# A change to a kernel

A Trainium2 kernel in Tile for eight cores. Each change is traced through the code before it is run; then its result is given, and at the end why.

## The inputs

From the reference program:

~~~python
D_MODEL = 1024
BATCH = 1
SEQ = 512
DEPTH = 1
DEC_BATCH = 1
DEC_SEQ = 512
PAST_LEN = 128
HEAD_DIM = 64
MIX_WIDTH = D_MODEL
A_WIDTH = MIX_WIDTH // 2
B_WIDTH = MIX_WIDTH - A_WIDTH
A_HEADS = A_WIDTH // HEAD_DIM
A_KV_HEADS = A_HEADS // 4
A_GROUP = A_HEADS // A_KV_HEADS
B_HEADS = B_WIDTH // HEAD_DIM
Q_BLOCK = 128
GRID_W = 64
WIN_ROWS = 8
WIN_COLS = 16
ROPE_THETA = 10000.0
ROPE_AXIS_DIM = HEAD_DIM // 2
D_FF = 4 * D_MODEL
EPS = 1e-6
IN_COLS = A_WIDTH + 2 * A_KV_HEADS * HEAD_DIM + 3 * B_WIDTH
kernel_name = "hybrid_gqa_axialrope_natten_encoder"
_drawn_inputs = setup_float32
def setup_float32(seed: int = 0) -> dict:
    key = jax.random.key(0)
    ks = jax.random.split(key, 16)
    f32 = jnp.float32
    def gain(k, shape):
        return (1.0 + 0.02 * jax.random.normal(k, shape)).astype(f32)
    def weight(k, shape, fan_in):
        return (jax.random.normal(k, shape) * fan_in ** -0.5).astype(f32)
    return {
        "x_prompt": jax.random.normal(ks[0], (BATCH, SEQ, D_MODEL), f32),
        "x_sample": jax.random.normal(ks[1], (DEC_BATCH, DEC_SEQ, D_MODEL), f32),
        "norm_attn_g": gain(ks[2], (DEPTH, D_MODEL)),
        "w_in": weight(ks[3], (DEPTH, D_MODEL, IN_COLS), D_MODEL),
        "q_norm_g": gain(ks[4], (DEPTH, HEAD_DIM)),
        "k_norm_g": gain(ks[5], (DEPTH, HEAD_DIM)),
        "nat_rel_bias": (0.1 * jax.random.normal(ks[6], (DEPTH, B_HEADS, 2 * WIN_ROWS - 1, 2 * WIN_COLS - 1))).astype(f32),
        "out_norm_a_g": gain(ks[7], (DEPTH, A_WIDTH)),
        "out_norm_b_g": gain(ks[8], (DEPTH, B_WIDTH)),
        "w_out": weight(ks[9], (DEPTH, MIX_WIDTH, D_MODEL), MIX_WIDTH),
        "norm_mlp_g": gain(ks[10], (DEPTH, D_MODEL)),
        "w_up": weight(ks[11], (DEPTH, D_MODEL, D_FF), D_MODEL),
        "w_down": weight(ks[12], (DEPTH, D_FF, D_MODEL), D_FF),
        "final_norm_g": gain(ks[13], (D_MODEL,)),
    }
def setup_float32(seed=0):
    import zlib
    import numpy as np
    out = dict(_drawn_inputs(seed))
    spreads = {}
    factors = {'q_norm_g': 5.538,
     'k_norm_g': 4.674,
     'out_norm_a_g': 5.317,
     'out_norm_b_g': 5.513,
     'norm_mlp_g': 3.856,
     'final_norm_g': 2.729}
    for name, (base, spread) in spreads.items():
        noise = np.random.default_rng([zlib.crc32(name.encode()), seed]).standard_normal(out[name].shape)
        drawn = base * np.exp(spread * noise) if base else spread * noise
        out[name] = __import__('jax').numpy.asarray(drawn.astype(out[name].dtype))
    for name, factor in factors.items():
        out[name] = (out[name] * factor).astype(out[name].dtype)
    return out
def setup_inputs():
    return {k: jnp.asarray(v).astype(jnp.bfloat16) for k, v in setup_float32(0).items()}
~~~

## The kernel

This version passes the check below.

~~~python
from contextlib import ExitStack
import numpy as np
import concourse.bass as bass
from concourse import mybir
BF = mybir.dt.bfloat16
FH = mybir.dt.float16
F32 = mybir.dt.float32
ACTF = mybir.ActivationFunctionType
OP = mybir.AluOpType
AX = mybir.AxisListType
EPS = 1e-6
BIG = 1e30
GROUPS = [list(range(8))]
def input_shard_spec():
    eight = ("core_a", "core_b", "hbm")
    return {
        "nat_rel_bias": (None, eight, None, None),
        "w_up": (None, None, eight),
        "w_down": (None, eight, None),
    }
def _tables():
    p = np.arange(128)
    pos = np.zeros((128, 4, 2))
    for j in range(4):
        n = j * 128 + p
        pos[:, j, 0] = (n % 64) // 8
        pos[:, j, 1] = (n // 64) * 8 + n % 8
    fr = 10000.0 ** (-np.arange(16, dtype=np.float32) / 16)
    ang = pos[:, :, :, None] * fr
    cos = np.concatenate([np.cos(ang)] * 2, axis=2).reshape(128, 4, 64)
    sin = np.concatenate([-np.sin(ang), np.sin(ang)], axis=2).reshape(128, 4, 64)
    ident = np.eye(128)
    rev = ident[::-1]
    same = (p[:, None] // 4 == p[None, :] // 4) / 1024
    q = 127 - p
    qc = (q // 64) * 8 + q % 8
    delta = np.arange(32)[None, :] - qc[:, None] - 8
    ok = (delta >= -8) & (delta <= 7)
    mask = np.where(ok, 0.0, -1.0)[:, None, :].repeat(8, axis=1).reshape(128, 256)
    a = np.concatenate([ident, cos.reshape(128, 256), sin.reshape(128, 256), mask, rev, same], axis=1)
    return np.ascontiguousarray(a.astype(np.float16))
def kernel(tc, ins, outs):
    nc = tc.nc
    T, V, S, G, SP = nc.tensor, nc.vector, nc.scalar, nc.gpsimd, nc.sync
    consts = nc.inline_tensor(_tables(), name="consts")
    relpad = nc.dram_tensor("relpad", [1, 512], BF)
    relexp = nc.dram_tensor("relexp", [16, 15, 32], BF)
    zeros = nc.inline_tensor(np.zeros((1, 64), np.uint16), name="zeros")[:, :].bitcast(BF)
    with (tc.sbuf_pool(name="sb", bufs=1) as sb, tc.sbuf_pool(name="wk", bufs=2) as wk,
          tc.psum_pool(name="ps", bufs=4) as psp):
        def ps(shape, dt=F32, tag="mm"):
            return psp.tile(shape, dt, tag=tag, name="ps_" + tag)
        def t(shape, dt, name):
            return sb.tile(shape, dt, name=name)
        hT = [t([128, 8, 8, 64], BF, f"hT{s}") for s in range(2)]
        rsT = t([8, 2, 128], F32, "rsT")
        xgT = [t([128, 8, 8, 64], BF, f"xgT{s}") for s in range(2)]
        Y = [t([128, 2, 4, 64], BF, f"Y{s}") for s in range(2)]
        pieces = (((0, 2), (2, 2)), ((0, 2), (2, 1), (3, 1)))
        mo = [[t([128, 8, 256], BF, f"mo{s}{h}") for h in range(2)] for s in range(2)]
        go = [[t([128, 8, 256], BF, f"go{s}{h}") for h in range(2)] for s in range(2)]
        def rows(s, i):
            b, n = pieces[s][i]
            return b // 2, slice(b % 2 * 64, b % 2 * 64 + 64 * n)
        cst = t([128, 256 * 3 + 128 * 3], FH, "cst")
        gin_b = t([128, 8], BF, "gin_b")
        graw = t([128, 2, 64], BF, "graw")
        x = t([128, 1024], BF, "x")
        w = t([128, 8, 3, 2, 64], BF, "w")
        trev = t([128, 8, 32], BF, "trev")
        wo = t([128, 8, 1024], BF, "wo")
        wu = t([128, 8, 512], BF, "wu")
        wd = t([128, 4, 1024], BF, "wd")
        go_b = t([128, 8], BF, "go_b")
        gm_b = t([128, 8], BF, "gm_b")
        gf = t([128, 256], BF, "gf")
        win = ins["w_in"][0].rearrange("(p kb) c -> p kb c", kb=8)
        SP.dma_start(out=cst[:], in_=consts[:, :])
        G.dma_start(out=graw[:, 0], in_=bass.AP(ins["q_norm_g"], 0, [[0, 128], [1, 64]]))
        G.dma_start(out=graw[:, 1], in_=bass.AP(ins["k_norm_g"], 0, [[0, 128], [1, 64]]))
        G.dma_start(out=gin_b[:], in_=ins["norm_attn_g"].rearrange("o (p kb) -> p (o kb)", kb=8))
        pid = nc.partition_id()
        for s, nm in ((0, "x_prompt"), (1, "x_sample")):
            src = ins[nm].rearrange("o (r c) f -> (o r) c f", r=8)[:, bass.ds(pid * 8, 8), :]
            (S if s else SP).dma_start(out=x[s * 64:(s + 1) * 64, :], in_=src)
        S.preload_act_table_set("natural_log_exp_and_others")
        def load_w(cols):
            for m, b, lo, width in cols:
                idx = pid // 4 if width == 128 else pid
                SP.dma_start(out=w[:, :, m, b, :], in_=win[:, :, lo:lo + width][:, :, bass.ds(idx * 64, 64)])
        load_w(((0, 0, 0, 512), (1, 0, 512, 128), (0, 1, 768, 512), (1, 1, 1280, 512)))
        G.dma_start(out=relpad[:, 0:8], in_=zeros[:, 0:8])
        G.dma_start(out=relpad[:, 473:512], in_=zeros[:, 0:39])
        G.dma_start(out=relpad[:, 8:473], in_=ins["nat_rel_bias"].rearrange("o h a b -> (o h) (a b)"))
        def late_loads(after):
            for tile, src in ((wo[:, 0:4, :], ins["w_out"][0, 0:512, :].rearrange("(r dh) o -> r dh o", dh=4)),
                              (wo[:, 4:8, :], ins["w_out"][0, 512:1024, :].rearrange("(r dh) o -> r dh o", dh=4)),
                              (wu[:], ins["w_up"][0].rearrange("(kb p) c -> p kb c", p=128))):
                G.tensor_copy(out=tile[0:1, 0, 0:1], in_=after)
                SP.dma_start(out=tile, in_=src)
            for m, nm in ((0, "out_norm_a_g"), (1, "out_norm_b_g")):
                G.dma_start(out=go_b[:, m * 4:m * 4 + 4], in_=ins[nm].rearrange("o (r dh) -> r (o dh)", dh=4))
            G.dma_start(out=gm_b[:], in_=ins["norm_mlp_g"].rearrange("o (kb p) -> p (o kb)", p=128), allow_slow_non_contiguous=True)
            G.dma_start(out=gf[:], in_=bass.AP(ins["final_norm_g"], 0, [[0, 32], [256, 4], [1, 256]]))
        gqk = t([128, 2, 2, 2, 16], BF, "gqk")
        def const_tile(val, name):
            c = t([128, 1], F32, name)
            V.memset(c[:], val)
            return c
        eps = const_tile(EPS, "eps")
        zero = const_tile(0.0, "zero")
        ones = t([128, 128], BF, "ones")
        V.memset(ones[:], 1.0 / 512)
        warm = t([128, 512], BF, "warm")
        V.memset(warm[:], 0.0)
        identb = t([128, 128], BF, "identb")
        identh = cst[:, 0:128]
        identf = t([128, 128], F32, "identf")
        cosc = cst[:, 128:384].rearrange("p (j d) -> p j d", j=4)
        sinc = cst[:, 384:640].rearrange("p (j d) -> p j d", j=4)
        revb = t([128, 128], BF, "revb")
        same = t([128, 128], F32, "same")
        mask = t([128, 256], F32, "mask")
        tabC = t([128, 4, 2, 64], FH, "tabC")
        tabS = t([128, 4, 2, 64], FH, "tabS")
        kz = [[t([128, 512], FH, f"kz{m}{s}") for s in range(2)] for m in range(2)]
        bias_e = t([128, 2, 2, 8, 8], BF, "bias_e")
        def rstd(out, ss, scale=1.0, r_=None):
            S.activation(out, ss, ACTF.Ln, bias=eps[r_ or slice(0, ss.shape[0])], scale=scale)
            S.activation(out, out, ACTF.Exp, bias=zero[r_ or slice(0, ss.shape[0])], scale=-0.5)
        cc_ctx = tc.collective(replica_groups=GROUPS, sems=30,
                               shared_outs=[a[:] for a in hT + [rsT] + xgT + Y + mo[0] + mo[1] + go[0] + go[1]])
        with cc_ctx as cc:
            sems = iter(cc.sems)
            def send(out, in_, **kw):
                sem = next(sems)
                inc = cc.remote_dma_broadcast_einops(out, in_, remote_sem=sem, **kw)
                cc.wait_inc(sem, inc, acquire=[out])
            junk = t([128, 1024], BF, "junk")
            ss0 = t([128, 1], F32, "ss0")
            rs0 = t([128, 1], F32, "rs0")
            rsmine = t([1, 2, 2, 64], F32, "rsmine")
            hmine = t([128, 8, 2, 64], BF, "hmine")
            wf = t([128, 8, 3, 2, 64], FH, "wf")
            xT = t([128, 8, 128], BF, "xT")
            bias_s = t([128, 8, 32], BF, "bias_s")
            ginq = t([128, 8], BF, "ginq")
            E = mybir.EngineType
            order = ExitStack()
            order.enter_context(tc.manual_schedule(engines={E.PE, E.DVE, E.Activation, E.SP, E.Pool}))
            if True:
                V.tensor_copy(out=identb[:], in_=identh)
                V.tensor_copy(out=identf[:], in_=identh)
                def warmup(n):
                    wps = ps([128, 512])
                    for _ in range(n):
                        T.matmul(wps[:], lhsT=warm[:, 0:128], rhs=warm[:], start=True, stop=True)
                def fold(cols):
                    for m, b in cols:
                        src = w[:, :, m, b, :]
                        g_ = ginq if (m, b) == (0, 1) else gin_b
                        if m < 2 and b == 0:
                            for h in range(2):
                                V.tensor_tensor(out=wf[:, :, m, 0, h * 32:h * 32 + 32].rearrange("p k (a f) -> p k a f", a=2),
                                                in0=src.rearrange("p k (a h f) -> p k h a f", a=2, h=2)[:, :, h],
                                                in1=g_[:].unsqueeze(2).unsqueeze(3).to_broadcast([128, 8, 2, 16]), op=OP.mult)
                        else:
                            (G if m == 2 else V).tensor_tensor(out=wf[:, :, m, b, :], in0=src, in1=g_[:].unsqueeze(2).to_broadcast([128, 8, 64]), op=OP.mult)
                V.tensor_scalar(ginq[:], gin_b[:], 0.125, None, OP.mult)
                warmup(8)
                tps = ps([128, 8, 128], BF, "ax")
                for kb in range(8):
                    T.transpose(tps[:, kb, :], x[:, kb::8], identb[:])
                for kh in range(2):
                    o_ = hmine[:, kh * 4:kh * 4 + 4].rearrange("p k s t -> p (k s t)")
                    i_ = tps[:, kh * 4:kh * 4 + 4, :].rearrange("p k t -> p (k t)")
                    if kh:
                        S.copy(o_, i_)
                    else:
                        V.tensor_copy(out=o_, in_=i_)
                S.activation(junk[:], x[:], ACTF.Square, accum_out=ss0[:])
                for kh in range(2):
                    send(hT[0][:, kh * 4:kh * 4 + 4], hmine[:, kh * 4:kh * 4 + 4, 0, :], repeat="R p k t -> S p k R t")
                rstd(rs0[:], ss0[:], 1.0 / 1024)
                fold(((0, 0), (1, 0), (0, 1), (1, 1)))
                xps = ps([128, 8, 128], BF, "ax")
                for kb in range(8):
                    T.transpose(xps[:, kb, :], x[:, kb * 128:kb * 128 + 128], identb[:])
                for kh in range(2):
                    S.copy(xT[:, kh * 4:kh * 4 + 4], xps[:, kh * 4:kh * 4 + 4])
                warmup(6)
                rps = ps([1, 128], F32, "ax")
                T.matmul(rps[:], lhsT=rs0[:], rhs=identf[:], start=True, stop=True)
                V.tensor_copy(out=rsmine[:], in_=rps[:].rearrange("p (s t) -> p s t", s=2).unsqueeze(2).to_broadcast([1, 2, 2, 64]))
                V.tensor_copy(out=w[0:1, 0, 2, :, 0:1], in_=rsmine[:, :, 0, 0:1])
                load_w(((2, 0, 640, 128), (2, 1, 1792, 512)))
                send(rsT[:], rsmine[:].rearrange("p s d t -> p s (d t)"), repeat="R p s t -> S (R p) s t")
                for kh in range(2):
                    send(hT[1][:, kh * 4:kh * 4 + 4], hmine[:, kh * 4:kh * 4 + 4, 1, :], repeat="R p k t -> S p k R t")
                G.dma_start(out=relexp[:, :, :], in_=bass.AP(relpad, 0, [[1, 16], [31, 15], [1, 32]]))
                for m in range(2):
                    for s in range(2):
                        G.memset(kz[m][s][(1 - m) * 64:(2 - m) * 64, :], 0.0)
                G.memset(bias_e[:], -BIG)
                for m in range(2):
                    V.tensor_scalar(gqk[:, m], graw[:, m].rearrange("p (a h f) -> p h a f", a=2, h=2), 1.0 if m else 0.125, None, OP.mult)
                    gg = gqk[:, m].rearrange("p h a f -> p (h a f)")
                    V.tensor_tensor(out=tabC[:, :, m, :], in0=cosc,
                                    in1=gg.unsqueeze(1).to_broadcast([128, 4, 64]), op=OP.mult)
                    for h in range(2):
                        V.tensor_tensor(out=tabS[:, :, m, h * 32:h * 32 + 32],
                                        in0=sinc[:, :, h * 32:h * 32 + 32],
                                        in1=gg[:, 32 - h * 32:64 - h * 32].unsqueeze(1).to_broadcast([128, 4, 32]), op=OP.mult)
                V.tensor_copy(out=revb[:], in_=cst[:, 896:1024])
                V.tensor_copy(out=same[:], in_=cst[:, 1024:1152])
                V.tensor_scalar(mask[:], cst[:, 640:896], BIG, None, OP.mult)
            for i2 in range(2):
                SP.dma_start(out=trev[i2 * 64:(i2 + 1) * 64], in_=bass.AP(relexp, 8 * 480 * i2, [[32, 8], [480, 8], [1, 256]]))
            late_loads(hT[0][0:1, 4, 0, 0:1])
            yt = [[t([128, 4, 64], BF, f"yt{s}{a}") for a in range(2)] for s in range(2)]
            yT = [[t([64, 512], BF, f"yT{s}{a}") for a in range(2)] for s in range(2)]
            qk = [t([128, 4, 2, 2, 64], FH, f"qk{s}") for s in range(2)]
            vv = [t([128, 4, 2, 66], BF, f"vv{s}") for s in range(2)]
            for s in range(2):
                G.memset(vv[s][:, :, :, 64:66], 1.0)
            qT = [t([128, 512], FH, f"qT{s}") for s in range(2)]
            qTe = [t([128, 2, 64], FH, f"qTe{s}") for s in range(2)]
            rsc = t([128, 2, 4], F32, "rsc")
            def run(g, n=100):
                for _ in range(n):
                    if next(g, 1) == 1:
                        return False
                return True
            pj = {}
            def part(s, j, lo, hi, c0, c1):
                if (s, j) not in pj:
                    pj[s, j] = ps([128, 512])
                for kb in range(lo, hi):
                    T.matmul(pj[s, j][:, c0:c1], lhsT=hT[s][:, kb, 2 * j:2 * j + 2, :].rearrange("p R t -> p (R t)"),
                             rhs=wf[:, kb].rearrange("p a b d -> p (a b d)")[:, c0:c1], start=kb == 0, stop=kb == 7)
            def evac_qk(s, j):
                S.activation(qk[s][:, j].rearrange("p a b d -> p (a b d)"), pj[s, j][:, 0:256], ACTF.Copy, scale=rsc[:, s, j:j + 1])
            def project0():
                for j in range(4):
                    part(0, j, 0, 4, 0, 256)
                rp = ps([128, 2, 8], F32, "ax")
                for s in range(2):
                    T.matmul(rp[:, s, :], lhsT=rsT[:, s, :], rhs=identf[0:8, 0:8], start=True, stop=True)
                for o in range(2):
                    V.tensor_copy(out=rsc[o * 64:o * 64 + 64], in_=rp[o * 64:o * 64 + 64, :, o::2])
                for j in range(4):
                    part(0, j, 4, 8, 0, 256)
                    evac_qk(0, j)
                yield
            def project1():
                for j in range(4):
                    part(1, j, 0, 4, 0, 256)
                    if j == 3:
                        yield
                    part(1, j, 4, 8, 0, 256)
                    yield
                    evac_qk(1, j)
                    yield
            def project_v(s):
                def proj(p, j):
                    for kb in range(8):
                        T.matmul(p.rearrange("p a d -> p (a d)"), lhsT=hT[s][:, kb, 2 * j:2 * j + 2, :].rearrange("p R t -> p (R t)"),
                                 rhs=wf[:, kb, 2].rearrange("p b d -> p (b d)"), start=kb == 0, stop=kb == 7)
                def evac(p, j):
                    S.activation(vv[s][:, j, :, 0:64], p, ACTF.Copy, scale=rsc[:, s, j:j + 1])
                if s:
                    p = ps([128, 4, 2, 64])
                    for j in range(4):
                        proj(p[:, j], j)
                        yield
                    for j in range(4):
                        evac(p[:, j], j)
                        if j == 1:
                            yield
                else:
                    for j in (0, 2):
                        p = ps([128, 2, 2, 64], F32, "ax")
                        for i in range(2):
                            proj(p[:, i], j + i)
                            if i == 0:
                                yield
                        if j:
                            yield
                            V.tensor_tensor(out=vv[0][:, 2:4, :, 0:64], in0=p[:], in1=rsc[:, 0, 2:4].unsqueeze(2).unsqueeze(3).to_broadcast([128, 2, 2, 64]), op=OP.mult)
                        else:
                            for i in range(2):
                                evac(p[:, i], i)
                        yield
                    return
                yield
            def rope(s):
                e = G if s else V
                h = []
                for jp in range(2):
                    js = slice(2 * jp, 2 * jp + 2)
                    xa = qk[s][:, js, :, 0, :]
                    sq = wk.tile([128, 2, 2, 64], BF, name="sq")
                    t1 = wk.tile([128, 2, 2, 64], FH, name="t1")
                    t2 = wk.tile([128, 2, 2, 64], FH, name="t2")
                    rr = wk.tile([128, 2, 2], F32, name="rr")
                    h.append((xa, sq, t1, t2, rr))
                    e.tensor_tensor(out=sq[:], in0=xa, in1=xa, op=OP.mult)
                    if not s:
                        V.tensor_reduce(out=rr[:], in_=sq[:], axis=AX.X, op=OP.add)
                        rstd(rr[:], rr[:], 1.0 / 64)
                    e.tensor_tensor(out=t1[:], in0=xa, in1=tabC[:, js], op=OP.mult)
                    for hf in range(2):
                        (G if jp else e).tensor_tensor(out=t2[:, :, :, hf * 32:hf * 32 + 32], in0=xa[:, :, :, 32 - hf * 32:64 - hf * 32],
                                        in1=tabS[:, js, :, hf * 32:hf * 32 + 32], op=OP.mult)
                    if s:
                        yield
                if s:
                    rr2 = wk.tile([128, 2, 2, 2], F32, name="rr2", bufs=1)
                    for i in range(2):
                        V.tensor_reduce(out=rr2[:, i], in_=h[i][1][:], axis=AX.X, op=OP.add)
                        if i == 0:
                            yield
                    rstd(rr2[:], rr2[:], 1.0 / 64)
                    h = [(*h[i][:4], rr2[:, i]) for i in range(2)]
                    yield
                for xa, sq, t1, t2, rr in h:
                    e.tensor_tensor(out=t1[:], in0=t1[:], in1=t2[:], op=OP.add)
                    e.tensor_tensor(out=xa, in0=t1[:], in1=rr[:].unsqueeze(3).to_broadcast([128, 2, 2, 64]), op=OP.mult)
                yield
                pq = ps([128, 4, 128], FH, "ax")
                pk = ps([128, 4, 128], FH, "ax")
                for jj in ((0, 1), (2, 3)):
                    c_ = slice(jj[0] * 128, jj[0] * 128 + 256)
                    for j in jj:
                        T.transpose(pk[:, j, :], qk[s][:, j, 1].rearrange("p b d -> p (b d)"), identh)
                    for j in jj:
                        T.transpose(pq[:, j, :], qk[s][:, j, 0].rearrange("p b d -> p (b d)"), identh)
                    if s == 0:
                        S.copy(kz[0][s][0:64, c_], pk[0:64].rearrange("p j t -> p (j t)")[:, c_])
                        V.tensor_copy(out=qT[s][:, c_], in_=pq[:].rearrange("p j t -> p (j t)")[:, c_])
                        yield
                if s:
                    yield
                    V.tensor_copy(out=kz[0][s][0:64, :], in_=pk[0:64].rearrange("p j t -> p (j t)"))
                    yield
                    V.tensor_copy(out=qT[s][:], in_=pq[:].rearrange("p j t -> p (j t)"))
                    yield
                S.copy(kz[1][s][64:128, :], pk[64:128].rearrange("p j t -> p (j t)"))
                V.tensor_copy(out=qTe[s][:], in_=pq[:].rearrange("p j (b t) -> p (j b) t", b=2)[:, ::7, :])
                yield
            def bias_tables():
                G.tensor_tensor(out=bias_s[:].rearrange("p a b -> p (a b)"), in0=trev[:].rearrange("p a b -> p (a b)"),
                                in1=mask[:], op=OP.add)
                for lo in range(2):
                    half = 1 - lo
                    for blk in range(2):
                        G.tensor_copy(out=bias_e[half * 64:half * 64 + 64, lo, blk], in_=trev[half * 64:half * 64 + 64, :, 8 + blk * 8:16 + blk * 8])
            class Unit:
                def __init__(u, s, a, i):
                    u.s, u.a, u.i = s, a, i
                def scores(u):
                    s, i = u.s, u.i
                    p = u.p = ps([128, 2, 256])
                    if u.a:
                        T.matmul(p[:].rearrange("p a k -> p (a k)"), lhsT=qT[s][:, i * 128:(i + 1) * 128], rhs=kz[0][s][:], start=True, stop=True)
                        return
                    for jj in range(2):
                        j = i * 2 + jj
                        if j < 3:
                            brhs = bias_s[:].rearrange("p r (b c) -> p b r c", c=8)
                            q_ = qT[s][:, 64 + 128 * j:192 + 128 * j]
                            k_ = kz[1][s][:, 128 * j:128 * j + 256]
                        else:
                            brhs = bias_e[:].rearrange("p l b r c -> p (l b r c)")
                            q_ = qTe[s][:].rearrange("p a b -> p (a b)")
                            k_ = kz[1][s][:].rearrange("p (a b) -> p a b", b=128)[:, ::3, :]
                        T.matmul(p[:, jj, :], lhsT=revb[:], rhs=brhs, start=True, stop=False)
                        T.matmul(p[:, jj, :], lhsT=q_, rhs=k_, start=False, stop=True)
                def softmax(u):
                    p = u.p
                    u.P = wk.tile([128, 512], FH, name="P", tag="P", bufs=4)
                    nm = wk.tile([128, 2], F32, name="nm", tag="nm", bufs=4)
                    if u.a:
                        V.tensor_reduce(out=nm[:, 0:1], in_=p[:].rearrange("p a k -> p (a k)"), axis=AX.X, op=OP.max, negate=True)
                        S.activation(u.P[:], p[:].rearrange("p a k -> p (a k)"), ACTF.Exp, bias=nm[:, 0:1])
                        return
                    V.tensor_reduce(out=nm[:], in_=p[:], axis=AX.X, op=OP.max, negate=True)
                    for jj in range(2):
                        S.activation(u.P[:, jj * 256:jj * 256 + 256], p[:, jj, :], ACTF.Exp, bias=nm[:, jj:jj + 1])
                def transpose(u, act):
                    pt = ps([128, 4, 128], FH, "ax")
                    for k in range(4):
                        T.transpose(pt[:, k, :], u.P[:, k * 128:(k + 1) * 128], identh)
                    u.PT = wk.tile([128, 4, 128], FH, name="PT", tag="PT", bufs=3)
                    if act:
                        S.copy(u.PT[:], pt[:])
                    else:
                        V.tensor_copy(out=u.PT[:], in_=pt[:])
                def values(u, scale=True):
                    s, i, PT = u.s, u.i, u.PT
                    y = ps([128, 2, 66], F32, "ax")
                    rc = wk.tile([128, 2], F32, name="rc", tag="rc", bufs=4)
                    if u.a:
                        for kt in range(4):
                            T.matmul(y[:, 0, 0:65], lhsT=PT[:, kt, :], rhs=vv[s][:, kt, 0, 0:65], start=kt == 0, stop=kt == 3)
                        V.reciprocal(rc[:, 0:1], y[:, 0, 64:65])
                    else:
                        for jj in range(2):
                            j = i * 2 + jj
                            kts = (j, j + 1) if j < 3 else (0, 3)
                            for k in range(2):
                                T.matmul(y[:, jj, 0:65], lhsT=PT[:, jj * 2 + k, :], rhs=vv[s][:, kts[k], 1, 0:65], start=k == 0, stop=k == 1)
                        V.reciprocal(rc[:], y[:, :, 64])
                    u.y, u.rc = y, rc
                    if scale:
                        u.scale()
                def scale(u):
                    s, i, y, rc = u.s, u.i, u.y, u.rc
                    if u.a:
                        V.tensor_scalar(yt[s][0][:, i, :], y[:, 0, 0:64], rc[:, 0:1], None, OP.mult)
                    else:
                        V.tensor_tensor(out=yt[s][1][:, 2 * i:2 * i + 2, :], in0=y[:, :, 0:64],
                                        in1=rc[:].unsqueeze(2).to_broadcast([128, 2, 64]), op=OP.mult)
            def ship(s, m):
                yp = ps([64, 512], BF, "ax")
                for i in range(4):
                    if m == 0:
                        o_ = yp[:, i * 128:(i + 1) * 128]
                    elif i < 3:
                        o_ = yp[:, 64 + 128 * i:192 + 128 * i]
                    else:
                        o_ = yp[:].rearrange("p (a b) -> p a b", b=64)[:, ::7, :]
                    T.transpose(o_, yt[s][m][:, i, :], identb[:])
                S.copy(yT[s][m][:], yp[:])
                send(Y[s][:, m], yT[s][m][:].rearrange("p (S t) -> p S t", S=8),
                     rearrange="R (dl dh) S t -> S (R dl) dh t", sizes=dict(dh=4))
            def units(s):
                return [Unit(s, True, i) for i in range(4)] + [Unit(s, False, i) for i in range(2)]
            x1mine = [t([128, 8, 64], BF, f"x1mine{s}") for s in range(2)]
            x1r = [t([128, 2, 256], BF, f"x1r{s}") for s in range(2)]
            r2 = [t([128, 2], F32, f"r2{s}") for s in range(2)]
            acc = [t([128, 2], F32, f"acc{s}") for s in range(2)]
            def wout(s):
                sq = wk.tile([128, 2, 4, 64], BF, name="sqy", bufs=1)
                Yn = wk.tile([128, 2, 4, 64], BF, name="Yn")
                rb = wk.tile([128, 2, 64], F32, name="rb")
                def square(m):
                    G.tensor_tensor(out=Yn[:, m], in0=Y[s][:, m], in1=go_b[:, m * 4:m * 4 + 4].unsqueeze(2).to_broadcast([128, 4, 64]), op=OP.mult)
                    V.tensor_tensor(out=sq[:, m], in0=Y[s][:, m], in1=Y[s][:, m], op=OP.mult)
                def rms(m):
                    p = ps([128, 64], F32, "ax")
                    for dh in range(4):
                        T.matmul(p[:], lhsT=ones[:], rhs=sq[:, m, dh, :], start=dh == 0, stop=dh == 3)
                    rstd(rb[:, m], p[:])
                def scale(m):
                    V.tensor_tensor(out=Yn[:, m], in0=Yn[:, m], in1=rb[:, m].unsqueeze(1).to_broadcast([128, 4, 64]), op=OP.mult)
                for step, m in ((square, 0), *(((square, 1), (rms, 0), (scale, 0)) if s else ((rms, 0), (square, 1), (scale, 0))),
                                (rms, 1), (scale, 1)):
                    step(m)
                    yield
                for oh in range(2):
                    p = ps([128, 4, 64])
                    for m in range(2):
                        for o4 in range(4):
                            ob = oh * 4 + o4
                            for k in range(4 * m, 4 * m + 4):
                                T.matmul(p[:, o4, :], lhsT=wo[:, k, ob * 128:(ob + 1) * 128], rhs=Yn[:, m, k % 4, :], start=k == 0 and o4 == 0, stop=k == 7 and o4 == 3)
                        if oh == 0 and m == 0:
                            yield
                    sl = slice(oh * 4, oh * 4 + 4)
                    V.tensor_tensor(out=x1mine[s][:, sl], in0=p[:], in1=xT[:, sl, s * 64:s * 64 + 64], op=OP.add)
                    send(xgT[s][:, sl], x1mine[s][:, sl], repeat="R p k t -> S p k R t")
                    yield
            def row_sums(a, r_=slice(0, 128)):
                p = ps([128, a.shape[1]], F32, "ax")
                T.matmul(p[r_], lhsT=same[r_, r_], rhs=a[r_], start=True, stop=True)
                return p
            def residual(s):
                p = ps([64, 8, 128], BF, "ax")
                for kb in range(8):
                    T.transpose(p[:, kb, :], x1mine[s][:, kb, :], identb[:])
                x1n = wk.tile([64, 1024], BF, name="x1n", bufs=1)
                S.copy(x1n[:], p[:].rearrange("p k f -> p (k f)"))
                for h in range(2):
                    SP.dma_start(out=x1r[s][:, h, :], in_=x1n[h * 32:h * 32 + 32, :])
                yield
                for h in range(2):
                    S.activation(junk[:, 0:256], x1r[s][:, h], ACTF.Square, accum_out=acc[s][:, h:h + 1])
                yield
                p = row_sums(acc[s])
                V.tensor_scalar(r2[s][:], p[:], EPS, None, OP.add)
                V.reciprocal(r2[s][:], r2[s][:])
                yield
            uT = [t([128, 4, 4, 8, 16], BF, f"uT{s}") for s in range(2)]
            def fold_up():
                for kb in range(8):
                    G.tensor_tensor(out=wu[:, kb], in0=wu[:, kb], in1=gm_b[:, kb:kb + 1].to_broadcast([128, 512]), op=OP.mult)
                    yield
            def up(s):
                for h, f in [(h, f) for h in range(s + 1) for f in range(4)]:
                    nb = 2 if s else 4
                    p = ps([128, 128 * nb])
                    for kb in range(8):
                        T.matmul(p[:].rearrange("p (R t) -> p R t", R=8), lhsT=wu[:, kb, f * 128:(f + 1) * 128],
                                 rhs=xgT[s][:, kb, :, h * 32:h * 32 + nb * 16], start=kb == 0, stop=kb == 7)
                        if s == 0 and f == 0 and kb == 3:
                            yield
                    r = wk.tile([128, 512], F32, name="relu", tag="relu", bufs=2)
                    pv, rv = (a_.rearrange("p (R b t) -> p b R t", R=8, b=nb) for a_ in (p[:], r[:, 0:128 * nb]))
                    for lo, hi in ((0, 2), (2, 4)) if s == 0 and f == 3 else ((0, nb),):
                        S.activation(rv[:, lo:hi], pv[:, lo:hi], ACTF.Relu)
                        if s == 0 and f < 3:
                            yield
                        V.tensor_tensor(out=uT[s][:, f, h * 2 + lo:h * 2 + hi], in0=rv[:, lo:hi], in1=rv[:, lo:hi], op=OP.mult)
                    yield
            def down(s):
                for b in range(4):
                    dn = wk.tile([128, 4, 256], BF, name="dn", bufs=3)
                    lo = b % 2 * 64
                    inner = s == 1 and b >= 2
                    for q in range(2):
                        qs, ns = (slice(0, 4), slice(q * 128, q * 128 + 128)) if inner else (slice(q * 2, q * 2 + 2), slice(0, 256))
                        p = ps([128, 512])
                        pv = p[:].rearrange("p (a n) -> p a n", a=4 if inner else 2)
                        for f in range(4):
                            T.matmul(pv, lhsT=uT[s][:, f, b].rearrange("p R t -> p (R t)"),
                                     rhs=wd[:, f].rearrange("p (a n) -> p a n", a=4)[:, qs, ns], start=f == 0, stop=f == 3)
                        if q or inner:
                            S.copy(dn[:, qs, ns], pv)
                        else:
                            V.tensor_copy(out=dn[:, qs, ns], in_=pv)
                        if (s, b, q) == (0, 1, 0):
                            yield
                        if inner or q:
                            ms = ns if inner else slice(0, 256)
                            send(mo[s][b // 2][lo:lo + 64, :, ms], dn[:, :, ms], rearrange="R (S t) q n -> S (t q) R n", sizes=dict(t=16))
                    yield
            def finish(s, i):
                b, n = pieces[s][i]
                h, r_ = rows(s, i)
                m_ = mo[s][h][r_]
                x2 = wk.tile([128, 256], F32, name="x2", bufs=4)
                ac = wk.tile([128, 2], F32, name="acc2", bufs=4)
                parts = 2 if s and i else 1
                if parts == 2:
                    y = wk.tile([128, 256], F32, name="y")
                for c in range(parts):
                    cs = slice(256 // parts * c, 256 // parts * (c + 1))
                    if parts == 1:
                        h4 = wk.tile([128, 4, 256], F32, name="h4", bufs=1)
                        dsum = wk.tile([128, 256], F32, name="dsum")
                        g_ = 128 if s else 256
                        G.tensor_tensor(out=h4[:, :, :g_], in0=m_[:, 0:4, :g_], in1=m_[:, 4:8, :g_], op=OP.add)
                        G.tensor_tensor(out=h4[:, 0:2, :g_], in0=h4[:, 0:2, :g_], in1=h4[:, 2:4, :g_], op=OP.add)
                        G.tensor_tensor(out=dsum[:, :g_], in0=h4[:, 0, :g_], in1=h4[:, 1, :g_], op=OP.add)
                        if s:
                            V.tensor_reduce(dsum[:, g_:], m_[:, :, g_:].rearrange("p R n -> p n R"), AX.X, OP.add)
                        yield
                    else:
                        dsum = ps([128, 128], F32, "ax")
                        for R in range(8):
                            T.matmul(dsum[r_], lhsT=identb[r_, r_], rhs=m_[:, R, cs], start=R == 0, stop=R == 7)
                    V.scalar_tensor_tensor(x2[r_, cs], dsum[r_], r2[s][r_, h:h + 1], x1r[s][r_, h, cs], OP.mult, OP.add)
                    if parts == 2:
                        G.tensor_tensor(out=y[r_, cs], in0=x2[r_, cs], in1=gf[r_, cs], op=OP.mult)
                    if s and i != 1:
                        V.tensor_tensor_reduce(junk[r_, cs], x2[r_, cs], x2[r_, cs], 1.0, 0.0, OP.mult, OP.add, accum_out=ac[r_, c:c + 1])
                    else:
                        S.activation(junk[r_, cs], x2[r_, cs], ACTF.Square, accum_out=ac[r_, c:c + 1])
                    yield
                pr = ps([128, 1], F32, "ax")
                for c in range(parts):
                    T.matmul(pr[r_], lhsT=same[r_, r_], rhs=ac[r_, c:c + 1], start=c == 0, stop=c == parts - 1)
                r3 = wk.tile([128, 1], F32, name="r3", bufs=4)
                rstd(r3[r_], pr[r_], r_=r_)
                if parts == 2:
                    yield
                fo = t([128, 256], BF, f"fo{s}{b}")
                if parts == 2:
                    V.tensor_scalar(fo[r_], y[r_], r3[r_], None, OP.mult)
                else:
                    V.scalar_tensor_tensor(fo[r_], x2[r_], r3[r_], gf[r_], OP.mult, OP.mult)
                for hs in (slice(0, 64), slice(64, 128)) if (s, i) == (1, 0) else (r_,):
                    send(go[s][h][hs], fo[hs], repeat="R p n -> S p R n")
                    yield
                dst = outs[s][0].rearrange("(r R c) (q n) -> r (c q) R n", r=8, R=8, q=4)
                for r in range(2 * n):
                    (S if (s, i) == (1, 2) and r % 2 else SP).dma_start(out=dst[b * 2 + r], in_=go[s][h][r_.start + r * 32:r_.start + r * 32 + 32])
                yield
            p0, p1, r0, r1 = project0(), project1(), rope(0), rope(1)
            w0, w1 = wout(0), wout(1)
            u0, u1 = up(0), up(1)
            d0, d1 = down(0), down(1)
            n0, n1 = residual(0), residual(1)
            f = {(s, i): finish(s, i) for s in range(2) for i in range(len(pieces[s]))}
            def seq(*gs):
                for g in gs:
                    run(g, 1)
            def go_(*gs):
                return [lambda g=g: run(g, 1) for g in gs]
            v0, v1 = project_v(0), project_v(1)
            g = fold_up()
            run(p0)
            run(r0, 1)
            seq(p1, p1, p1, p1, p1, p1)
            run(r0, 1)
            run(p1, 1)
            run(r0)
            run(p1, 1)
            fold(((2, 0), (2, 1)))
            a, b = units(0), units(1)
            a[0].scores()
            a[1].scores()
            a[2].scores()
            a[0].softmax()
            bias_tables()
            seq(p1, r1, r1, v0)
            a[1].softmax()
            run(v0, 2)
            a[3].scores()
            a[2].softmax()
            run(r1, 1)
            a[3].softmax()
            a[0].transpose(False)
            run(v0, 2)
            a[4].scores()
            a[1].transpose(True)
            a[4].softmax()
            a[0].values()
            run(r1, 2)
            a[5].scores()
            a[5].softmax()
            a[2].transpose(False)
            run(v1, 1)
            a[1].values()
            a[3].transpose(True)
            a[2].values()
            run(v1, 1)
            a[4].transpose(False)
            a[3].values()
            a[5].transpose(True)
            run(r1, 3)
            run(g, 2)
            ship(0, 0)
            a[4].values(False)
            a[5].values(False)
            a[4].scale()
            a[5].scale()
            ship(0, 1)
            G.tensor_copy(out=wd[0:1, 0, 0:1], in_=yT[0][1][0:1, 0:1])
            SP.dma_start(out=wd[:], in_=ins["w_down"][0].rearrange("(kb p) c -> p kb c", p=128))
            b[0].scores()
            run(w0, 1)
            run(v1, 1)
            run(w0, 1)
            run(v1, 1)
            b[0].softmax()
            b[1].scores()
            b[2].scores()
            run(w0, 1)
            run(g, 1)
            run(w0, 2)
            run(v1, 1)
            b[1].softmax()
            run(w0, 2)
            b[0].transpose(True)
            run(v1, 1)
            b[2].softmax()
            run(g)
            run(w0, 1)
            run(r1, 1)
            run(w0)
            b[1].transpose(False)
            b[0].values()
            b[3].scores()
            b[2].transpose(True)
            b[3].softmax()
            b[1].values()
            b[4].scores()
            b[4].softmax()
            run(u0, 1)
            b[3].transpose(True)
            b[2].values()
            b[5].scores()
            b[5].softmax()
            run(n0, 1)
            run(u0, 1)
            b[4].transpose(False)
            b[3].values()
            run(u0, 2)
            b[5].transpose(False)
            b[4].values()
            ship(1, 0)
            run(u0, 2)
            b[5].values()
            run(u0, 2)
            ship(1, 1)
            seq(w1, w1, d0, w1, w1, d0, w1, w1, n0, d0, w1, w1, w1, f[0, 0], d0, n0, n1, d0, f[0, 0])
            seq(u1, f[0, 1], f[0, 0], u1, u1, n1, u1, f[0, 0], u1)
            seq(d1, f[0, 1], n1, d1, f[0, 1], u1, f[1, 0], u1, f[0, 1], u1, f[1, 0], d1, f[1, 0], d1, f[1, 0], f[1, 0])
            seq(f[1, 1], f[1, 1], f[1, 2], f[1, 2], f[1, 1], f[1, 1], f[1, 2], f[1, 1], f[1, 2], f[1, 2])
            order.close()
~~~

## The check

Each version is built for the chip and then run in the instruction-level simulator with its race detector on. The run must end, and the outputs must be finite and agree with the reference within bounds. A version can fail by a data race, a semaphore race, a deadlock, NaN or inf, wrong values, a read of memory that it has not written, or a refusal by the build. The simulator fills memory that was never written with NaN and refuses most reads of bytes that still belong to an earlier tile. Tile gives a tile its slot at its first write; tiles of one tag take their slots in the order in which the code first writes them, while other ready work may be reordered; a deadlock over slots is found when the kernel is built.

## Change 1, to the kernel above

~~~diff
--- before.py
+++ after.py
@@ -123,7 +123,7 @@
         mask = t([128, 256], F32, "mask")
         tabC = t([128, 4, 2, 64], FH, "tabC")
         tabS = t([128, 4, 2, 64], FH, "tabS")
-        kz = [[t([128, 512], FH, f"kz{m}{s}") for s in range(2)] for m in range(2)]
+        kT = [t([128, 512], FH, f"kT{s}") for s in range(2)]
         bias_e = t([128, 2, 2, 8, 8], BF, "bias_e")
         def rstd(out, ss, scale=1.0, r_=None):
             S.activation(out, ss, ACTF.Ln, bias=eps[r_ or slice(0, ss.shape[0])], scale=scale)
@@ -198,9 +198,6 @@
                 for kh in range(2):
                     send(hT[1][:, kh * 4:kh * 4 + 4], hmine[:, kh * 4:kh * 4 + 4, 1, :], repeat="R p k t -> S p k R t")
                 G.dma_start(out=relexp[:, :, :], in_=bass.AP(relpad, 0, [[1, 16], [31, 15], [1, 32]]))
-                for m in range(2):
-                    for s in range(2):
-                        G.memset(kz[m][s][(1 - m) * 64:(2 - m) * 64, :], 0.0)
                 G.memset(bias_e[:], -BIG)
                 for m in range(2):
                     V.tensor_scalar(gqk[:, m], graw[:, m].rearrange("p (a h f) -> p h a f", a=2, h=2), 1.0 if m else 0.125, None, OP.mult)
@@ -224,7 +221,6 @@
             for s in range(2):
                 G.memset(vv[s][:, :, :, 64:66], 1.0)
             qT = [t([128, 512], FH, f"qT{s}") for s in range(2)]
-            qTe = [t([128, 2, 64], FH, f"qTe{s}") for s in range(2)]
             rsc = t([128, 2, 4], F32, "rsc")
             def run(g, n=100):
                 for _ in range(n):
@@ -336,18 +332,15 @@
                     for j in jj:
                         T.transpose(pq[:, j, :], qk[s][:, j, 0].rearrange("p b d -> p (b d)"), identh)
                     if s == 0:
-                        S.copy(kz[0][s][0:64, c_], pk[0:64].rearrange("p j t -> p (j t)")[:, c_])
+                        S.copy(kT[s][:, c_], pk[:].rearrange("p j t -> p (j t)")[:, c_])
                         V.tensor_copy(out=qT[s][:, c_], in_=pq[:].rearrange("p j t -> p (j t)")[:, c_])
                         yield
                 if s:
                     yield
-                    V.tensor_copy(out=kz[0][s][0:64, :], in_=pk[0:64].rearrange("p j t -> p (j t)"))
+                    V.tensor_copy(out=kT[s][:], in_=pk[:].rearrange("p j t -> p (j t)"))
                     yield
                     V.tensor_copy(out=qT[s][:], in_=pq[:].rearrange("p j t -> p (j t)"))
                     yield
-                S.copy(kz[1][s][64:128, :], pk[64:128].rearrange("p j t -> p (j t)"))
-                V.tensor_copy(out=qTe[s][:], in_=pq[:].rearrange("p j (b t) -> p (j b) t", b=2)[:, ::7, :])
-                yield
             def bias_tables():
                 G.tensor_tensor(out=bias_s[:].rearrange("p a b -> p (a b)"), in0=trev[:].rearrange("p a b -> p (a b)"),
                                 in1=mask[:], op=OP.add)
@@ -362,18 +355,18 @@
                     s, i = u.s, u.i
                     p = u.p = ps([128, 2, 256])
                     if u.a:
-                        T.matmul(p[:].rearrange("p a k -> p (a k)"), lhsT=qT[s][:, i * 128:(i + 1) * 128], rhs=kz[0][s][:], start=True, stop=True)
+                        T.matmul(p[:].rearrange("p a k -> p (a k)"), lhsT=qT[s][0:64, i * 128:(i + 1) * 128], rhs=kT[s][0:64], start=True, stop=True)
                         return
                     for jj in range(2):
                         j = i * 2 + jj
                         if j < 3:
                             brhs = bias_s[:].rearrange("p r (b c) -> p b r c", c=8)
-                            q_ = qT[s][:, 64 + 128 * j:192 + 128 * j]
-                            k_ = kz[1][s][:, 128 * j:128 * j + 256]
+                            q_ = qT[s][64:128, 64 + 128 * j:192 + 128 * j]
+                            k_ = kT[s][64:128, 128 * j:128 * j + 256]
                         else:
                             brhs = bias_e[:].rearrange("p l b r c -> p (l b r c)")
-                            q_ = qTe[s][:].rearrange("p a b -> p (a b)")
-                            k_ = kz[1][s][:].rearrange("p (a b) -> p a b", b=128)[:, ::3, :]
+                            q_ = qT[s][64:128].rearrange("p (a b) -> p a b", b=64)[:, ::7, :]
+                            k_ = kT[s][64:128].rearrange("p (a b) -> p a b", b=128)[:, ::3, :]
                         T.matmul(p[:, jj, :], lhsT=revb[:], rhs=brhs, start=True, stop=False)
                         T.matmul(p[:, jj, :], lhsT=q_, rhs=k_, start=False, stop=True)
                 def softmax(u):
~~~

### Trace

1. Hunks in order.
- `kz[m][s]` (four [128,512] FH tiles) becomes `kT[s]` (two).
- Four Pool memsets of the zero halves of `kz` go.
- `qTe` goes.
- In `rope`, the K evacuations write all 128 partitions of `kT[s]` from `pk[:]`. The final block (`S.copy(kz[1]…)`, `V.tensor_copy(out=qTe…)`, `yield`) goes.
- In `Unit.scores`, lhsT and rhs become 64-partition slices: 0:64 for `u.a`, 64:128 otherwise. For j = 3 the stationary operand is a two-dimensional free pattern of `qT`.
Semaphore code, PSUM tags and the tags of the `wk` pool are unchanged. SBUF shrinks by two 1 KiB tiles and one 256 B tile per partition.

2. Names. Do any `kz` or `qTe` uses remain? The uses in the original are the declarations, the memsets, the two evacuation paths in `rope`, the final block, and `scores`. Each is edited or deleted. `finish`, `wout`, `ship` and `late_loads` use neither name, so there is no undefined name.

3. Who writes `kT[0]` before the first read? Generator `r0` now runs thus. Trip 1 ends at the `yield` after the xa multiplications. Trip 2 does jj = (0,1), c_ = 0:256, writes `kT[0][:, 0:256]` and `qT[0][:, 0:256]`, then yields. `run(r0)` does jj = (2,3), c_ = 256:512, yields, and ends. `a[0].scores()` comes after `run(r0)`, so all 512 columns and 128 partitions are written first. The reads are traced after the writes, so Tile's dependency tracking orders S and V before T.

4. `r1` loses a yield, so its trips need counting. The yields are: two in the `jp` loop, one at i == 0 of the reduction, one after `rstd`, one after the xa products, one after the transposes, one after the `kT` copy and one after the `qT` copy, which is eight. The calls are `seq(p1, r1, r1, v0)` for 2, `run(r1, 1)` for 3, `run(r1, 2)` for 5, `run(r1, 3)` for 8. The eighth trip writes `qT[1]`, and `b[0].scores()` follows. The later `run(r1, 1)` meets StopIteration; `next(g, 1)` returns 1 and `run` returns False. Nothing is skipped, and b[4] and b[5] read `kT[1][64:128]`, which is written in trip seven.

5. Contents. `qk[s][:, j, 1]` rearranged "p b d -> p (b d)" puts b = 0 (the A head) on partitions 0:64 after the transpose and b = 1 (the B head) on 64:128. Before, the A units contracted 128 rows with `kz[0]` zero on 64:128; the product was q_A·k_A. Now the 64 rows 0:64 give the same sum. B units likewise used `kz[1]`, zero on 0:64; now rows 64:128. The zero rows contributed nothing, so the values agree.

6. Column selection. j = 0: q columns 64:192, k columns 0:256. j = 2: q 320:448, k 256:512. j = 3: `qT` as 8 blocks of 64 with `::7` gives blocks 0 and 7, columns 0:64 and 448:512. The old `qTe` took `pq` as (j b) blocks with `::7`, the same two blocks. `k_` takes 128-blocks 0 and 3 as before. Output is 128 × 256 in each case, matching `p[:, jj, :]`.

7. Is the operand shape legal for the engine? lhsT [64, 2, 64] has steps of 448 and 1 and 128 columns in all; the partition step is one row, and no later dim moves across partitions, as the Trainium skill's SBUF page requires. A strided stationary read already occurs in `T.transpose(tps[:, kb, :], x[:, kb::8], …)`, though with one free dim. `rhs` patterns of several dims already feed a 2-D output (`brhs`, `k_`). Whether the builder takes two free dims on the stationary side is not shown by any printed line; the engine's operands are multi-dim patterns. This stays a residual doubt, not a finding.

8. Row tile. lhsT and rhs both start at partition 64, an allowed start (0/32/64/96), with K = 64, so the rows are 64..127. `finish(1, 2)` already has `lhsT=identb[r_, r_]` and `rhs=m_[:, R, cs]` with r_ = 64:128. That one writes 64 partitions, while the new one writes 128 from partition 0. The column start 0 is legal. `rp` in `project0` has K = 8 with 128 output partitions, so a short K with full columns is also built.

9. Does the mixed accumulation collide? `T.matmul(p[:, jj, :], lhsT=revb[:], rhs=brhs, start=True, stop=False)` has K = 128, then the q·k matmul has K = 64 on rows 64:128, in the same bank and quadrants. The PSUM page warns of two writes from different row tiles of one tiling mode into one bank × quadrant. The first matmul occupies all four row groups, including the two that the second needs, so they are not two disjoint row tiles of one mode. Matmuls also start and complete in program order. The warned case would need rows 0:64 and 64:128 writing one bank. A-unit and B-unit score tiles are distinct tiles of "mm", each padded to a bank, and two live tiles never share one. A bank is reused only after S and V have read the old tile. No collision follows from the lines.

10. Flags. For jj = 0 the bias matmul starts with columns 0:256; its q·k matmul adds. For jj = 1 the bias start clears the bank's bits, but group jj = 0 is already complete and its data stays. The order is unchanged. The second matmul writes all 128 partitions and 256 columns whose bits the first has set, so it accumulates.

11. `pk` and `pq` life. For s = 0, S now reads 128 partitions of `pk` columns 0:256, then T writes columns 256:512 of the same bank. S reading and T writing one bank are serialised by Tile's bank tracking, as they were with the 64-row read. For s = 1 `pk` and `pq` were held until the ninth trip; now their last readers are trips seven and eight, earlier in every queue. Slots of tag "ax" free sooner, so no new slot cycle can arise. The PSUM read and the FH write keep the same engines: S for s = 0, V for s = 1, both legal on PSUM.

12. Removed Pool memsets: did anything wait on them? Only readers of `kz`. `G.memset(bias_e[:], -BIG)` remains ahead of `bias_tables()`. No remote semaphore lies in the removed lines, and the iterator `cc.sems` is consumed as before. No partition of `kT` or `qT` is left unwritten: both copies cover 0:128.

13. Weighing. No race, missing write or changed value was found; space only shrinks. The riskiest new access is `q_ = qT[s][64:128]…[:, ::7, :]` as stationary operand, accumulated on a K = 128 bias group. The start partition matches `k_`, and the overlap of rows with the first matmul closes the collision question; the remaining risk is a build refusal of the two-dim stationary pattern. The forecast is a pass.

Verdict before the run: it passes the check (chance of passing: 77 in 100).

### Result

The version was refused by the build.

~~~text
AssertionError: matmul: the stationary operand (lhsT) lowers to [[512, 64], [448, 2], [1, 64]], which must be a [K, M] pattern with exactly one free dimension (got 3 dims including the partition dim); slice or rearrange lhsT so its free dims merge (the compiler back end: "RHS AP can only have one free dimension")
~~~

## Trying a fix

The message refuses an lhsT that lowers to [[512, 64], [448, 2], [1, 64]]: 64 partitions with a row of 512, then two blocks of 64 columns that lie 7 * 64 = 448 apart. Only the new j = 3 line `q_ = qT[s][64:128]...[:, ::7, :]` gives this. Step 7 left its legality open as a doubt. The blocks 0 and 7 are not adjacent, so their dims cannot merge. The removed `qTe` had gathered them. A repair can supply one dense run of 128 columns on partitions 64:128, where `k_` starts. A `qTe` holding only the B head does that, copied from `pq` at its old place in `rope`. `k_` and `brhs` are moving operands and stay; every other new lhsT is a single run of 128 columns.

~~~diff
--- before.py
+++ after.py
@@ -222,4 +222,5 @@
                 G.memset(vv[s][:, :, :, 64:66], 1.0)
             qT = [t([128, 512], FH, f"qT{s}") for s in range(2)]
+            qTe = [t([128, 2, 64], FH, f"qTe{s}") for s in range(2)]
             rsc = t([128, 2, 4], F32, "rsc")
             def run(g, n=100):
@@ -342,4 +343,6 @@
                     V.tensor_copy(out=qT[s][:], in_=pq[:].rearrange("p j t -> p (j t)"))
                     yield
+                V.tensor_copy(out=qTe[s][64:128], in_=pq[64:128].rearrange("p j (b t) -> p (j b) t", b=2)[:, ::7, :])
+                yield
             def bias_tables():
                 G.tensor_tensor(out=bias_s[:].rearrange("p a b -> p (a b)"), in0=trev[:].rearrange("p a b -> p (a b)"),
@@ -366,5 +369,5 @@
                         else:
                             brhs = bias_e[:].rearrange("p l b r c -> p (l b r c)")
-                            q_ = qT[s][64:128].rearrange("p (a b) -> p a b", b=64)[:, ::7, :]
+                            q_ = qTe[s][64:128].rearrange("p a b -> p (a b)")
                             k_ = kT[s][64:128].rearrange("p (a b) -> p a b", b=128)[:, ::3, :]
                         T.matmul(p[:, jj, :], lhsT=revb[:], rhs=brhs, start=True, stop=False)
~~~

The rearranged `qTe` has one free dim of 128, so the refusal should go. The ninth trip of `r1` returns and runs at the later `run(r1, 1)`, before `b[5].scores()` reads `qTe[1]`; `run(r0)` fills `qTe[0]` before any scores. `pq` lives as long as in the passing kernel. Partitions 0:64 of `qTe` are neither written nor read. The risk left is the K = 64 matmul accumulating on the K = 128 bias, which the build error hid. A pass is likely. Chance of passing: 86 in 100.

The patched version passed the check.

The run confirms that the build takes the dense `lhsT` and that the check passes with it, the accumulation of K = 64 on K = 128 included; the patched version was not run on a chip. The patch cures the fault. It gives up the removal of `qTe`, its copy and the last `yield` of `rope`, while the merged `kT` and the dropped memsets stay. No other `lhsT` in the change needs mending.

## Why change 1 failed

The deciding rule comes from the build's assertion: the stationary operand of a matmul must be a [K, M] pattern with exactly one free dimension. Before the change, `qTe[s][:].rearrange("p a b -> p (a b)")` protected the j = 3 matmul, because the gathered copy is dense in each partition and its two dims merge. The slices for j < 3 and for `u.a` were contiguous before and stay so.

On a chip. The build refuses this version, so no program exists and nothing reaches a chip.

The trace in hindsight. Step 7 went wrong: it wrote the right shape, then left the case as "a residual doubt, not a finding". It drew comfort from `x[:, kb::8]`, which has a single free dim with step 8, and from `brhs` and `k_`, which are moving operands; neither tests two free dims on the stationary side.

The printed code held a clue: the original copied to `qTe` only to feed `lhsT`, while the equally blocked `k_` went straight in as `rhs` with `[:, ::3, :]`. Other `lhsT` operands that span two dims, such as `hT[s][:, kb, 2 * j:2 * j + 2, :]`, are merged by `rearrange`. That asymmetry pointed to a one-dim limit without proving it.

Step 13 ranked this operand as riskiest, yet forecast a pass. The eight-yield count of step 4 and the column choice of step 6 agree with the code. Step 9's conclusion that no collision follows agrees with the pass of the patched version, which keeps that accumulation.

Two details of the trace are false without bearing on the refusal. Step 1 counts "one 256 B tile", but `qTe` was a list of two such tiles, one per `s`. Step 11 says that the engines stay the same, but for s = 1 the B half of K moves from S, in `S.copy(kz[1][s][64:128, :], …)`, to V.

To carry over. When a change gives a matmul a new `lhsT`, for instance by removing a staging copy, write out the new pattern's steps and counts and check that its free dims merge into one; a blocked pattern accepted as `rhs` shows nothing about the stationary side.
